# A change to a kernel

A Trainium2 kernel in raw Bass. Each change is traced through the code before it is run; then its result is given, and at the end why.

## The inputs

From the reference program:

~~~python
D_MODEL = 1024
BATCH = 1
SEQ = 512
DEPTH = 1
SSD_EXPAND = 2
D_INNER = SSD_EXPAND * D_MODEL
SSD_HEAD_DIM = 64
SSD_HEADS = D_INNER // SSD_HEAD_DIM
SSD_GROUPS = 4
SSD_HEADS_PER_GROUP = SSD_HEADS // SSD_GROUPS
D_STATE = 128
CONV_WIDTH = 4
CHUNK = 128
D_CONV = D_INNER + 2 * SSD_GROUPS * D_STATE
POOL_WIDTH = D_MODEL
POOL_WINDOWS = (2, 4, 8, 16)
POOL_GROUPS = len(POOL_WINDOWS)
POOL_GROUP_DIM = POOL_WIDTH // POOL_GROUPS
N_BRANCHES = 2
D_IN_PROJ = D_INNER + D_CONV + SSD_HEADS + POOL_WIDTH + N_BRANCHES * D_MODEL
N_EXPERTS = 32
TOP_K = 4
D_EXPERT = D_MODEL
SWIGLU_LIMIT = 7.0
SWIGLU_ALPHA = 1.702
MOE_BLOCK = 128
D_PLE = 256
EPS = 1e-6
kernel_name = "hybrid_ssd_pool_moe_block"
_drawn_inputs = setup_inputs
def setup_inputs(seed: int = 0) -> dict:
    key = jax.random.key(seed)
    ks = jax.random.split(key, 32)
    f32 = jnp.float32
    nrm = lambda k, shape, s: jax.random.normal(k, shape, f32) * s
    gain = lambda k, shape: 1.0 + 0.02 * jax.random.normal(k, shape, f32)
    dt_init = jnp.exp(jax.random.uniform(ks[7], (DEPTH, SSD_HEADS), f32, np.log(1e-3), np.log(1e-1)))
    return {
        "x": nrm(ks[0], (BATCH, SEQ, D_MODEL), 1.0),
        "p": nrm(ks[1], (DEPTH, BATCH, SEQ, D_PLE), 1.0),
        "mix_norm_g": gain(ks[2], (DEPTH, D_MODEL)),
        "w_in": nrm(ks[3], (DEPTH, D_MODEL, D_IN_PROJ), D_MODEL ** -0.5),
        "conv_w": nrm(ks[4], (DEPTH, CONV_WIDTH, D_CONV), CONV_WIDTH ** -0.5),
        "conv_b": nrm(ks[5], (DEPTH, D_CONV), 0.02),
        "dt_bias": dt_init + jnp.log(-jnp.expm1(-dt_init)),
        "a_log": jnp.log(jax.random.uniform(ks[8], (DEPTH, SSD_HEADS), f32, 1.0, 16.0)),
        "d_skip": gain(ks[9], (DEPTH, SSD_HEADS)),
        "ssd_norm_g": gain(ks[10], (DEPTH, D_INNER)),
        "w_ssd_out": nrm(ks[11], (DEPTH, D_INNER, D_MODEL), D_INNER ** -0.5),
        "pool_w": nrm(ks[12], (DEPTH, POOL_GROUPS, POOL_GROUP_DIM, POOL_GROUP_DIM), POOL_GROUP_DIM ** -0.5),
        "pool_scale": gain(ks[13], (DEPTH, POOL_WIDTH)),
        "w_mix_out": nrm(ks[14], (DEPTH, D_MODEL, D_MODEL), D_MODEL ** -0.5),
        "ffn_norm_g": gain(ks[15], (DEPTH, D_MODEL)),
        "w_router": nrm(ks[16], (DEPTH, D_MODEL, N_EXPERTS), D_MODEL ** -0.5),
        "b_router": nrm(ks[17], (DEPTH, N_EXPERTS), 0.01),
        "w_gate_up": nrm(ks[18], (DEPTH, N_EXPERTS, D_MODEL, 2 * D_EXPERT), D_MODEL ** -0.5),
        "b_gate_up": nrm(ks[19], (DEPTH, N_EXPERTS, 2 * D_EXPERT), 0.02),
        "w_down": nrm(ks[20], (DEPTH, N_EXPERTS, D_EXPERT, D_MODEL), D_EXPERT ** -0.5),
        "b_down": nrm(ks[21], (DEPTH, N_EXPERTS, D_MODEL), 0.02),
        "ple_norm_g": gain(ks[22], (DEPTH, D_MODEL)),
        "w_ple_gate": nrm(ks[23], (DEPTH, D_MODEL, D_MODEL), D_MODEL ** -0.5),
        "w_ple_proj": nrm(ks[24], (DEPTH, D_PLE, D_MODEL), D_PLE ** -0.5),
        "final_norm_g": gain(ks[25], (D_MODEL,)),
    }
def setup_inputs(seed=0):
    import zlib
    import numpy as np
    out = dict(_drawn_inputs(seed))
    spreads = {}
    factors = {'d_skip': 3.636,
     'b_router': 3.105,
     'b_gate_up': 6.429,
     'b_down': 7.399,
     'ple_norm_g': 46.752,
     'final_norm_g': 7.863}
    for name, (base, spread) in spreads.items():
        noise = np.random.default_rng([zlib.crc32(name.encode()), seed]).standard_normal(out[name].shape)
        drawn = base * np.exp(spread * noise) if base else spread * noise
        out[name] = __import__('jax').numpy.asarray(drawn.astype(out[name].dtype))
    for name, factor in factors.items():
        out[name] = (out[name] * factor).astype(out[name].dtype)
    return out
~~~

## The kernel

This version passes the check below. Parts that the changes do not touch are left out, as marked.

~~~python
import math
import numpy as np
from contextlib import ExitStack
import concourse.bass as bass
from concourse import mybir
F32 = mybir.dt.float32
BF16 = mybir.dt.bfloat16
I32 = mybir.dt.int32
U32 = mybir.dt.uint32
F32R = mybir.dt.float32r
ACT = mybir.ActivationFunctionType
ALU = mybir.AluOpType
AX = mybir.AxisListType
P = 128
SEQ = 512
CH = SEQ // P
DM = 1024
KD = DM // P
DI = 2048
GR = 4
HG = 8
HEADS = GR * HG
HD = 64
GW = HG * HD
TAPS = 4
CT = 24
EPS = 1e-6
NE = 32
TOPK = 4
PASSES = SEQ // P
CHUNKS = 12
RING = 6
SPLIT = 3
UP, DN = 8, 4
ROWS = SEQ * TOPK
LIMIT, ALPHA = 7.0, 1.702
SILU_TOP = ALPHA * LIMIT / (1.0 + math.exp(-ALPHA * LIMIT))
# ... lines 38 to 44 left out
DPLE = 256
BIG = 1.0e30
LAST_ORDER = [(0, 0)] + [s for c in range(1, CH) for s in ((0, c), (1, c - 1))] + [(1, CH - 1)]
class Link:
    def __init__(self, eng, sem):
        self.eng, self.sem, self.n, self.base = eng, sem, 0, 0
    def __call__(self, ins):
        self.n += 1
        ins.then_inc(self.sem, 1)
        self.eng.wait_ge(self.sem, self.base + self.n)
# ... lines 55 to 68 left out
def fillers(g, c):
    if g + 1 < GR:
        n = g + 1
        return ([("X", n, 0), ("X", n, 1), ("X", n, 2)], [("X", n, 3), ("B", n), ("C", n)],
                [("Z", n, cc, 0) for cc in range(CH)], [("Z", n, cc, 1) for cc in range(CH)])[c]
    return [("U", c, 0), ("U", c, 1)] + ([("PO", c - 1, 0), ("PO", c - 1, 1)] if c else [])
def transpose_order():
    order = [("h", c, h) for c in range(CH) for h in range(2)] + [("par",), ("dt",)]
    for g in range(GR):
        order += [("xs", g, c) for c in range(CH)] + [("bt", g)]
        if g:
            order += [("y", g - 1, c) for c in range(CH)]
    order += [("y", GR - 1, c) for c in range(CH)]
    order += [("h2", c, h) for c in range(CH) for h in range(2)]
    return order
PROJ = {k: i for i, k in enumerate(projection_order())}
TRAN = {k: i for i, k in enumerate(transpose_order())}
CONV = [k for k in projection_order() if k[0] in "XBC"]
CONVN = {k: i for i, k in enumerate(CONV)}
def weight_order():
    order = [("Z", 0, 0), ("D",), ("X", 0, 0), ("X", 0, 1), ("BC", 0), ("Z", 0, 1)]
    for g in range(1, GR):
        order += [("X", g, 0), ("X", g, 1), ("BC", g), ("Z", g, 0), ("Z", g, 1)]
    order += [("U", c) for c in range(CH)]
    for q in range(4):
        order += [("GS", q), ("GP", q), ("SO", q, 0), ("SO", q, 1)]
    return order + [("M", i) for i in range(4)]
# ... lines 96 to 108 left out
MIX = weight_order()
MIXN = {k: i for i, k in enumerate(MIX)}
ENDS = {last_tile(k): i for i, k in enumerate(MIX) if k[0] != "M"}
RAWS, HIS = 3, 2
RAW_SLOT, HI_SLOT = [i % RAWS for i in range(len(MIX))], [i % HIS for i in range(len(MIX))]
RAW_PREV, HI_PREV = [i - RAWS for i in range(len(MIX))], [i - HIS for i in range(len(MIX))]
# ... lines 115 to 120 left out
DMAS = [2 if k[0] == "BC" else 1 for k in MIX]
RAW_COUNT = [16 * sum(DMAS[j] for j in range(i + 1) if RAW_SLOT[j] == RAW_SLOT[i]) for i in range(len(MIX))]
PASS_T = 2 * NE
def program(nc, x, p, mix_norm_g, w_in, conv_w, conv_b, dt_bias, a_log, d_skip, ssd_norm_g,
# ... lines 125 to 128 left out
    with ctx:
        top = [-(-nc.sbuf_base // 64) * 64]
        def here(name, shape, dt):
            off = top[0]
            top[0] = -(-(off + int(np.prod(shape[1:])) * mybir.dt.size(dt)) // 64) * 64
            assert top[0] <= nc.sbuf_usable_end, name
            return nc.alloc_sbuf_tensor_at(name, shape, dt, offset=off)
        def sem(name):
            return ctx.enter_context(nc.semaphore(name))
# ... lines 138 to 140 left out
        ones = here("ones", [P, P], F32)
# ... lines 142 to 148 left out
        bparts = here("bparts", [3 * NE, 3 * DM], BF16)
# ... lines 150 to 159 left out
        yrs = here("yrs", [P, 4 * GR], F32)
# ... lines 161 to 171 left out
        KB = 1024
# ... lines 173 to 237 left out
        gmix = here("gmix", [P, DM], F32)
# ... lines 239 to 253 left out
        X = here("X", [P, CH, DM], F32)
        top[0] = pooled_off
        braw = here("braw", [3 * NE, 3 * DM], F32)
        praw1 = here("praw1", [P, P], F32)
        praw2 = here("praw2", [32, P], F32)
# ... lines 259 to 296 left out
        gu_ps = ctx.enter_context(nc.psum_tensor("gu_ps", [P, 2 * DM], F32))
        et_ps = ctx.enter_context(nc.psum_tensor("et_ps", [P, DM], F32))
        dn_ps = ctx.enter_context(nc.psum_tensor("dn_ps", [P, DM], F32))
# ... lines 300 to 304 left out
        acum_rows = nc.dram_tensor("acum_rows", [HEADS, SEQ], F32, kind="Internal").ap()
        x1_rows = nc.dram_tensor("x1_rows", [SEQ, DM], F32, kind="Internal").ap()
        h_rows = nc.dram_tensor("h_rows", [SEQ, DM], F32, kind="Internal").ap()
        y_rows = nc.dram_tensor("y_rows", [ROWS, DM], F32, kind="Internal").ap()
        yT_rows = nc.dram_tensor("yT_rows", [GR - 1, P, 4 * SEQ], F32, kind="Internal").ap()
# ... lines 310 to 316 left out
        par_loaded, bias_loaded, gain_loaded = sem("par_loaded"), sem("bias_loaded"), sem("gain_loaded")
        p_loaded, x_again, gmix_loaded = sem("p_loaded"), sem("x_again"), sem("gmix_loaded")
# ... lines 319 to 328 left out
        pool_step, dve_step, act_step = sem("pool_step"), sem("dve_step"), sem("act_step")
# ... lines 330 to 368 left out
        def wait_proj(eng, key):
            eng.wait_ge(proj_done, PROJ[key] + 1)
        def free_proj(ins, key):
            return ins.then_inc(pfree[PROJ[key] % 2], 1)
        def wait_proj_read(eng, key):
            eng.wait_ge(pfree[PROJ[key] % 2], PROJ[key] // 2 + 1)
        def wait_tran(eng, key):
            eng.wait_ge(tran_done, TRAN[key] + 1)
        def free_tran(ins, key):
            return ins.then_inc(tfree[TRAN[key] % 2], 1)
        def wait_tran_read(eng, key):
            eng.wait_ge(tfree[TRAN[key] % 2], TRAN[key] // 2 + 1)
        def pb(key):
            return pbank[PROJ[key] % 2]
        def tb(key):
            return tbank[TRAN[key] % 2]
        def alone(eng):
            eng.sem_inc(passed[eng.engine], 1)
        def conv_dst(key):
            g = key[1]
            return {"X": lambda: xsT[:, key[2], :], "B": lambda: bT[g % 2][:, :],
                    "C": lambda: cT[g % 2][:, :]}[key[0]]()
        def conv_tile(key):
            g = key[1]
            return {"X": 4 * g + (key[2] if len(key) > 2 else 0), "B": 16 + g, "C": 20 + g}[key[0]]
        def chunk_at(j, e, i):
            return j * NE * CHUNKS + e * CHUNKS + UP + i
        def raw_loaded(j, e, i):
            return (j * (NE * CHUNKS // RING) + e * (CHUNKS // RING) + (UP + i) // RING + 1) * 16
        def passes(eng):
            with eng.Fori(1, PASSES) as j:
                rows = eng.value_load(maxcount[0:1, 0:1], min_val=0, max_val=SEQ)
                with eng.If(rows > j * P):
                    yield j
                eng.nop()
        @block.sync
        def _(sp):
            for c in range(CH):
                sp.dma_start(xin[:, c, :], x_v[:, c, :]).then_inc(x_loaded[c], 16)
            sp.dma_start(gmix[:, :], mix_norm_g[0].partition_broadcast(P)).then_inc(gmix_loaded, 16)
            def load(n):
                chunk, slot = MIX[n], RAW_SLOT[n]
                kind, a, raw = chunk[0], chunk[-1], w_raw[RAW_SLOT[n]]
                cols = {"Z": Z0 + 512 * (chunk[1] if n else 0) + 256 * a, "X": X0 + 512 * chunk[1] + 256 * a,
                        "U": U0 + 256 * a, "GS": GS0 + 256 * a, "GP": GP0 + 256 * a}.get(kind) if kind != "D" else DT0
                if kind == "D":
                    sp.dma_start(raw[:, 0:KD * P].rearrange("p (k f) -> p k f", k=KD), win_v[:, :, DT0:DT0 + P]
                                 ).then_inc(w_loaded[slot], 16)
                elif kind == "BC":
                    v = raw[:, :].rearrange("p (k s f) -> p s k f", k=KD, s=2)
                    sp.dma_start(v[:, 0], win_v[:, :, B0 + a * P:B0 + a * P + P]).then_inc(w_loaded[slot], 16)
                    sp.dma_start(v[:, 1], win_v[:, :, C0 + a * P:C0 + a * P + P]).then_inc(w_loaded[slot], 16)
                elif kind == "SO":
                    col = (2 * chunk[1] + a) * P
                    sp.dma_start(raw[:, :].rearrange("p (k f) -> p k f", k=2 * KD), wso_v[:, :, col:col + P]
                                 ).then_inc(w_loaded[slot], 16)
                elif kind == "M":
                    sp.dma_start(raw[:, :].rearrange("p (k f) -> p k f", k=KD), wmo_v[:, :, 256 * a:256 * a + 256]
                                 ).then_inc(w_loaded[slot], 16)
                else:
                    sp.dma_start(raw[:, :].rearrange("p (k f) -> p k f", k=KD), win_v[:, :, cols:cols + 256]
                                 ).then_inc(w_loaded[slot], 16)
            def spill(g):
                for c in (CH - 2, CH - 1):
                    wait_tran_read(sp, ("y", g, c))
                sp.dma_start(yT_rows[g], yT_raw[:, 3 * 4:4 * 4, :].rearrange("p k t -> p (k t)")).then_inc(y_spilled, 16)
            def pool_weights(c):
                if c:
                    wait_proj(sp, ("PO", c - 1, 1))
                sp.dma_start(pw[:, :, :], pool_w[0, c].rearrange("(i p) o -> p i o", p=P)).then_inc(pw_loaded, 16)
            load(0)
            for dst, src in ((praw1[0:8, :], mix_norm_g[0]), (praw1[8:104, :], conv_w[0].rearrange("t f -> (t f)")),
                             (praw1[104:128, :], conv_b[0]), (praw2[0:8, :], pool_scale[0]),
                             (praw2[8:24, :], ssd_norm_g[0]), (praw2[24:32, :], ple_norm_g[0])):
                sp.dma_start(dst, src.rearrange("(r q) -> r q", q=P)).then_inc(par_loaded, 16)
            for dst, src in ((dtb, dt_bias), (aexp, a_log), (dsk, d_skip), (brt, b_router)):
                sp.dma_start(dst[:, :], src[0].partition_broadcast(P)).then_inc(par_loaded, 16)
            load(1)
            load(2)
            sp.dma_start(wr[:, :, :], w_router[0].rearrange("(k p) e -> p k e", p=P)).then_inc(par_loaded, 16)
            for m in range(3):
                rows = slice(m * NE, m * NE + NE)
                sp.dma_start(braw[rows, 0:2 * DM], b_gate_up[0]).then_inc(bias_loaded, 16)
                sp.dma_start(braw[rows, 2 * DM:], b_down[0]).then_inc(bias_loaded, 16)
            for n in range(RAWS, len(MIX)):
                chunk = MIX[n]
# ... lines 455 to 476 left out
            wait_proj(sp, ("SO", 3, 1))
            sp.dma_start(fgain[:, :], ffn_norm_g[0].partition_broadcast(P)).then_inc(gain_loaded, 16)
            def gate_up(j, e, i, of, k):
                slot = (UP + i) % RING
                sp.wait_ge(lo_done, chunk_at(j, e, i) + 1)
                src = w_gate_up[0, bass.ds(of, 1), k * P:k * P + P, :].rearrange("o p f -> (o p) f")
                sp.dma_start(ring[slot][:, :], src).then_inc(e_loaded[slot], 16)
            def down(j, e, i, of, r):
                slot = (UP + i) % RING
                sp.wait_ge(lo_done, chunk_at(j, e, i) + 1)
                src = w_down[0, bass.ds(of, 1), 2 * r * P:(2 * r + 2) * P, :].rearrange("o (k p) f -> (o p) k f", p=P)
                sp.dma_start(ring[slot][:, :].rearrange("p (k f) -> p k f", k=2), src).then_inc(e_loaded[slot], 16)
            def weights(j, ahead=0):
                for k in range(ahead, UP):
                    gate_up(j, 0, k - UP, 0, k)
                with sp.Fori(0, NE - 1) as e:
                    for k in range(UP):
                        gate_up(j, e, k, e + 1, k)
                    for r in range(DN):
                        down(j, e, UP + r, e, r)
                for r in range(DN):
                    down(j, NE - 1, r, NE - 1, r)
                sp.wait_ge(lo_done, (j + 1) * NE * CHUNKS + RING)
                alone(sp)
# ... lines 501 to 513 left out
            for c in range(CH):
                sp.dma_start(x2[c][:, :], x1_rows[c * P:c * P + P, :]).then_inc(x2_loaded[c], 16)
            sp.dma_start(ogain[:, :], final_norm_g.partition_broadcast(P)).then_inc(ogain_loaded, 16)
            sp.wait_ge(moe_end, 1)
            for c in range(CH):
                rows = y_rows[c * ROWS // CH:(c + 1) * ROWS // CH, :].rearrange("(p k) d -> p k d", k=TOPK)
                for k in range(TOPK):
                    sp.dma_start(yr[c][:, k, :], rows[:, k, :]).then_inc(yr_loaded[c][k], 16)
            for c in range(CH):
                sp.wait_ge(o_done, c + 1)
# ... lines 524 to 527 left out
        def _(pool):
# ... lines 529 to 537 left out
            step(g.affine_select(out=strict[:], in_=strict[:], compare_op=ALU.is_ge, fill=0.0, base=-1,
                                 pattern=[[1, P]], channel_multiplier=-1))
            for m in range(3):
                step(g.affine_select(out=sel[:], in_=sel[:], compare_op=ALU.not_equal, fill=1.0,
                                     base=-NE * m, pattern=[[-1, NE]], channel_multiplier=1))
            iot = lambda o, pat, **k: step(g.iota(o, pat, allow_small_or_imprecise_dtypes=True, **k))
            iot(slotrow[:], [[1, P]], base=0, channel_multiplier=0)
            iot(erow[:], [[1, NE]], base=0, channel_multiplier=0)
            iot(krow[:], [[1, TOPK]], base=0, channel_multiplier=0)
            iot(invc[:], [[1, 16]], base=1, channel_multiplier=0)
            for c in range(CH):
                iot(tokv[:, c, :, 0], [[0, NE]], base=0, channel_multiplier=1)
                iot(tokv[:, c, :, 1], [[0, NE]], base=P * c, channel_multiplier=0)
            pool.sem_inc(consts_done, 1)
            pool.wait_ge(bias_loaded, 16 * 6)
            step(g.tensor_scalar(braw[:, DM:2 * DM], braw[:, DM:2 * DM], 1.0, None, ALU.add))
            for rows in (3 * NE, 2 * NE, NE):
                step(g.tensor_copy(bparts[0:rows, :], braw[0:rows, :]))
                if rows > NE:
                    step(g.tensor_tensor(braw[0:rows, :], braw[0:rows, :], bparts[0:rows, :], ALU.subtract))
            def row_load(s):
                gg, c = divmod(s, CH)
                if s >= 2:
                    pool.wait_ge(seg_done, s - 1)
                pool.dma_start(arow[s % 2][:, :, :],
                               acum_rows[gg * HG:gg * HG + HG, c * P:c * P + P].partition_broadcast(P)
                               ).then_inc(arow_loaded[s % 2], 16)
            pool.wait_ge(acum_stored, 16)
            row_load(0)
            row_load(1)
            pool.wait_ge(acum_exp, 3)
            for s in range(GR * CH):
                gg, c = divmod(s, CH)
                hs = slice(gg * HG, gg * HG + HG)
                pool.wait_ge(seg_done, s + 1)
                g.affine_select(out=seg[s % 2][:], in_=seg[s % 2][:], compare_op=ALU.is_ge, fill=-BIG, base=0,
# ... lines 574 to 601 left out
            def gather(m, col, steps):
                if not (isinstance(m, int) and m == 0):
                    pool.wait_ge(xg_loaded, 16 * m)
                    alone(pool)
                g.tensor_copy(icur[:, :], col).then_inc(idx_done, 1)
                pool.wait_ge(idx_done, steps)
                alone(pool)
                g.indirect_dma_start(out=xg[:, :], out_offset=None, in_=h_rows,
                                     in_offset=bass.IndirectOffsetOnAxis(ap=icur[:, 0:1], axis=0),
                                     bounds_check=SEQ - 1, oob_is_err=False
                                     ).then_inc(xg_loaded, 16)
            def scatter(n, col, steps):
                pool.wait_ge(y_evac, n + 2)
                alone(pool)
                g.tensor_copy(dcur[:, :], col).then_inc(idx_done, 1)
                pool.wait_ge(idx_done, steps)
                alone(pool)
                g.indirect_dma_start(out=y_rows, out_offset=bass.IndirectOffsetOnAxis(ap=dcur[:, 0:1], axis=0),
                                     in_=y_sb[:, :], in_offset=None, bounds_check=ROWS - 1,
                                     oob_is_err=False
                                     ).then_inc(y_stored, 16)
                pool.wait_ge(y_stored, 16 * n + 16)
                pool.sem_inc(y_free, 1)
# ... lines 625 to 649 left out
        def _(act):
            a = nc.scalar
            step = Link(act, act_step)
            def mix_high(n):
                size = KD * P if MIX[n][0] == "D" else 2 * DM
                act.wait_ge(w_loaded[RAW_SLOT[n]], RAW_COUNT[n])
                if HI_PREV[n] >= 0:
                    wait_proj(act, last_tile(MIX[HI_PREV[n]]))
                a.activation(w_hi[HI_SLOT[n]][:, 0:size], w_raw[RAW_SLOT[n]][:, 0:size], ACT.Copy).then_inc(w_high, 1)
            def ahead(key):
                if key in ENDS:
                    mix_high(ENDS[key] + HIS)
            def turned_h(c):
                for h in range(2):
                    key = ("h", c, h)
                    wait_tran(act, key)
                    a.activation(hT_h[:, 4 * h:4 * h + 4, c * P:c * P + P],
                                 tb(key)[:, :].rearrange("p (k t) -> p k t", k=4), ACT.Copy).then_inc(h_high, 1)
            for c in range(CH):
                act.wait_ge(x_loaded[c], 16)
                a.activation(xn[:, c, :], xin[:, c, :], ACT.Square, accum_out=ss[:, c:c + 1]).then_inc(x_squares, 1)
                act.wait_ge(ms_done, c + 1)
                a.activation(rstd[:, c:c + 1], rstd[:, c:c + 1], ACT.Sqrt).then_inc(x_sqrt, 1)
                if c:
                    turned_h(c - 1)
            mix_high(0)
            turned_h(CH - 1)
            wait_tran(act, ("par",))
            step(a.activation(par1[:, :], tb(("par",))[:, 0:P], ACT.Copy))
            free_tran(a.activation(par2[:, :], tb(("par",))[:, P:P + 32], ACT.Copy), ("par",))
            mix_high(1)
            step(a.activation(aexp[:, :], aexp[:, :], ACT.Exp))
            def silu(key):
                wait_proj_read(act, key)
                a.activation(conv_dst(key), acc[CONVN[key] % 2][:, :], ACT.Silu).then_inc(silu_done, 1)
            def tiles(keys):
                waiting = None
                for key in keys:
                    wait_proj(act, key)
                    if key[0] == "Z":
                        free_proj(a.activation(zs[key[1] % 2][:, key[2], 256 * key[3]:256 * key[3] + 256],
                                               pb(key)[:, 0:256], ACT.Silu), key)
# ... lines 692 to 717 left out
            def pool_out(key):
                if key[2] == 0:
                    return
                for i in range(2):
                    m = 2 * key[1] + i
                    free_proj(a.activation(pooled[:, m, :], pb((key[0], key[1], i))[:, :], ACT.Copy,
                                           scale=par2[:, m:m + 1]), (key[0], key[1], i))
# ... lines 725 to 741 left out
            def squares(s):
                gg, c = divmod(s, CH)
                act.wait_ge(y_done, s + 1)
                if s:
                    act.wait_ge(y_squares, s)
                a.activation(junk_y[:, :], zs[gg % 2][:, c, :], ACT.Square,
                             accum_out=yss[:, s:s + 1]).then_inc(y_squares, 1)
            def y_root(gg):
                act.wait_ge(y_ms, gg + 1)
                a.activation(yrs[:, 4 * gg:4 * gg + 4], yrs[:, 4 * gg:4 * gg + 4], ACT.Sqrt).then_inc(y_sqrt, 1)
            for gg in range(GR):
                for c in range(CH):
# ... lines 754 to 771 left out
            def turned_y(g):
                if g < GR - 1:
                    act.wait_ge(yT_loaded[g], 16)
                else:
                    for c in (CH - 2, CH - 1):
                        wait_tran_read(act, ("y", g, c))
                a.activation(yT_h[:, 4 * g:4 * g + 4, :], yT_raw[:, 4 * g:4 * g + 4, :], ACT.Copy).then_inc(yT_high, 1)
            def gates(kind, q, i):
                key = (kind, q, i)
                wait_proj(act, key)
                if q:
                    act.wait_ge(merged, 2 * q)
                free_proj(a.activation(gsig[(kind == "GP") * 2 + i][:, :], pb(key)[:, :], ACT.Sigmoid), key)
            def merged_high(m):
                act.wait_ge(merged, m + 1)
                a.activation(mT_h[:, m, :], mT_raw[:, m, :], ACT.Copy).then_inc(m_high, 1)
# ... lines 788 to 817 left out
            for c in range(CH):
# ... lines 819 to 821 left out
                act.wait_ge(ms_done, CH + c + 1)
                a.activation(rstd[:, c:c + 1], rstd[:, c:c + 1], ACT.Sqrt).then_inc(x1_sqrt, 1)
                if c >= 2:
                    act.wait_ge(logits_mm, c - 1)
# ... lines 826 to 836 left out
            def turned_high(t, dst, scale=1.0):
                act.wait_ge(et_done, t + 1)
                a.activation(dst[:, :, :], et_ps[:, :].rearrange("p (k t) -> p k t", k=KD), ACT.Copy, scale=scale
                             ).then_inc(et_hi, 1)
            def high(j, e, i):
                at, s = chunk_at(j, e, i), UP + i
                act.wait_ge(e_loaded[s % RING], raw_loaded(j, e, i))
                act.wait_ge(chunk_used, at + CHUNKS - SPLIT + 1)
                a.activation(split_h[s % SPLIT][:, :], ring[s % RING][:, :], ACT.Copy).then_inc(hi_done, 1)
            def gate(j, e, i, n):
                act.wait_ge(chunk_used, chunk_at(j, e, i) + CHUNKS + 1)
                act.wait_ge(act_done, n + 1)
                a.activation(silu_sb[:, :], gu_ps[:, 0:DM], ACT.Silu, scale=ALPHA).then_inc(silu_gate, 1)
            def y_out(j, e, i, n):
                act.wait_ge(chunk_used, chunk_at(j, e, i) + CHUNKS + 1)
                act.wait_ge(y_free, n + 1)
                a.activation(y_sb[:, :], dn_ps[:, :], ACT.Copy).then_inc(y_evac, 1)
# ... lines 854 to 898 left out
            for n, (part, c) in enumerate(LAST_ORDER):
# ... lines 900 to 907 left out
                act.wait_ge(f_ms, n + 1)
                a.activation(rstd[:, c:c + 1], rstd[:, c:c + 1], ACT.Sqrt).then_inc(f_sqrt, 1)
        @block.vector
        def _(dve):
            v = nc.vector
            step = Link(dve, dve_step)
            def mean_eps(dst, src, n):
                return v.tensor_scalar(dst, src, 1.0 / n, EPS, ALU.mult, ALU.add)
            def mix_low(n):
                size = KD * P if MIX[n][0] == "D" else 2 * DM
                dve.wait_ge(w_high, n + 1)
                v.tensor_tensor(w_lo[RAW_SLOT[n]][:, 0:size], w_raw[RAW_SLOT[n]][:, 0:size],
                                w_hi[HI_SLOT[n]][:, 0:size].bitcast(F32), ALU.subtract).then_inc(w_low, 1)
            def ahead(key):
                if key in ENDS:
                    mix_low(ENDS[key] + HIS)
            def turned_l(c):
                for h in range(2):
                    key = ("h", c, h)
                    dve.wait_ge(h_high, 2 * c + h + 1)
                    at = (slice(None), slice(4 * h, 4 * h + 4), slice(c * P, c * P + P))
                    free_tran(v.tensor_tensor(hT_l[at], tb(key)[:, :].rearrange("p (k t) -> p k t", k=4),
                                              hT_h[at].bitcast(F32), ALU.subtract), key)
            dve.wait_ge(gmix_loaded, 16)
            for c in range(CH):
                r = rstd[:, c:c + 1]
                dve.wait_ge(x_squares, c + 1)
                mean_eps(r, ss[:, c:c + 1], DM).then_inc(ms_done, 1)
                dve.wait_ge(x_sqrt, c + 1)
                step(v.reciprocal(r, r))
                v.scalar_tensor_tensor(xn[:, c, :], xin[:, c, :], r, gmix[:, :], ALU.mult, ALU.mult).then_inc(xn_done, 1)
                if c:
                    turned_l(c - 1)
            mix_low(0)
            turned_l(CH - 1)
            dve.wait_ge(consts_done, 1)
            step(v.reciprocal(invc[:, :], invc[:, :]))
            mix_low(1)
            wait_tran_read(dve, ("par",))
            def scaled(key, dst, gains):
                wait_tran(dve, key)
                free_tran(v.tensor_tensor(dst, tb(key)[:, :].rearrange("p (k t) -> p k t", k=4),
                                          gains.unsqueeze(2).to_broadcast([P, 4, P]), ALU.mult), key)
            def convolve(key):
                n, a = conv_tile(key), acc[CONVN[key] % 2]
                dve.wait_ge(acc_init, CONVN[key] + 1)
                for back in (1, 2, 3):
                    tap = 8 + (TAPS - 1 - back) * CT + n
                    o = v.scalar_tensor_tensor(a[:, back:], pb(key)[:, 0:SEQ - back], par1[:, tap:tap + 1],
                                               a[:, back:], ALU.mult, ALU.add)
                    if back < 3:
                        step(o)
                free_proj(o, key)
            def pool_mean(key):
                c, i = key[1:]
                m, width, s = 2 * c + i, 2 ** (c + 1), win[1 + c % 2]
                dve.wait_ge(win_sum, m + 1)
                step(v.scalar_tensor_tensor(pooled[:, m, :], s[:, 16:], 1.0 / width, win[0][:, 16:],
                                            ALU.mult, ALU.subtract))
                step(v.tensor_tensor(pooled[:, m, 0:width], s[:, 16:16 + width], invc[:, 0:width], ALU.mult))
                v.tensor_tensor(pooled[:, m, 0:width], pooled[:, m, 0:width], win[0][:, 16:16 + width],
                                ALU.subtract).then_inc(pooled_done, 1)
            def y_norm(gg):
                dve.wait_ge(y_squares, 4 * gg + 4)
                r = yrs[:, 4 * gg:4 * gg + 4]
                mean_eps(r, yss[:, 4 * gg:4 * gg + 4], GW).then_inc(y_ms, 1)
                dve.wait_ge(y_sqrt, gg + 1)
                step(v.reciprocal(r, r))
                for c in range(CH):
                    z = zs[gg % 2][:, c, :]
                    v.tensor_scalar(z, z, yrs[:, 4 * gg + c:4 * gg + c + 1], None, ALU.mult).then_inc(yn_done, 1)
            def y_out(gg):
                if gg:
                    dve.wait_ge(y_spilled, 16 * gg)
                for c in range(CH):
                    scaled(("y", gg, c), yT_raw[:, 12:16, c * P:c * P + P], par2[:, 8 + 4 * gg:12 + 4 * gg])
# ... lines 984 to 997 left out
            dve.wait_ge(dt_exp, 1)
            v.tensor_scalar(w[:], u[:], 1.0, None, ALU.add).then_inc(dt_dve, 1)
            convolve(("X", 0, 3))
            ahead(("X", 0, 3))
# ... lines 1002 to 1015 left out
            v.tensor_tensor(dstate[:], cb_ps[:, P:2 * P].rearrange("p (c h) -> p c h", c=CH), acum[:],
                            ALU.subtract).then_inc(acum_done, 1)
            heads = lambda t: t.rearrange("p (h d) -> p h d", h=HG)
            spread = lambda t, n: t.unsqueeze(2).to_broadcast([P, HG, n])
            dve.wait_ge(acum_exp, 3)
            ahead(("Z", 0, CH - 1, 1))
            for s in range(GR * CH):
# ... lines 1023 to 1025 left out
                v.tensor_tensor(seg[s % 2][:], arow[s % 2][:], spread(acum[:, c, hs], P),
                                ALU.subtract).then_inc(seg_done, 1)
                dve.wait_ge(decay_done, s + 1)
                dve.wait_ge(cb_done, s + 1)
# ... lines 1030 to 1054 left out
                if c < CH - 1:
# ... lines 1056 to 1058 left out
                    else:
                        step(v.tensor_tensor(heads(state[:, :]), heads(state[:, :]), spread(cdecay[:, c, hs], HD),
                                             ALU.mult))
                        v.tensor_tensor(state[:, :], state[:, :], st_ps[:, :], ALU.add).then_inc(state_done, 1)
            def turned_yl(g):
                dve.wait_ge(yT_high, g + 1)
                v.tensor_tensor(yT_l[:, 4 * g:4 * g + 4, :], yT_raw[:, 4 * g:4 * g + 4, :],
                                yT_h[:, 4 * g:4 * g + 4, :].bitcast(F32), ALU.subtract).then_inc(yT_low, 1)
            def pool_gate(m):
                wait_proj_read(dve, ("PO", m // 2, m % 2))
                wait_proj_read(dve, ("GP", m // 2, m % 2))
                v.tensor_tensor(mT_raw[:, m, :], pooled[:, m, :], gsig[2 + m % 2][:, :], ALU.mult).then_inc(mixed, 1)
            def merge(m):
                key = ("SO", m // 2, m % 2)
                gs = gsig[m % 2]
                wait_proj(dve, key)
                wait_proj_read(dve, ("GS", m // 2, m % 2))
                free_proj(v.tensor_tensor(gs[:, :], pb(key)[:, :], gs[:, :], ALU.mult), key)
                wait_proj_read(dve, key)
                dve.wait_ge(mixed, m + 1)
                v.tensor_tensor(mT_raw[:, m, :], mT_raw[:, m, :], gs[:, :], ALU.add).then_inc(merged, 1)
            def merged_low(m):
                dve.wait_ge(m_high, m + 1)
                v.tensor_tensor(mT_l[:, m, :], mT_raw[:, m, :], mT_h[:, m, :].bitcast(F32), ALU.subtract
                                ).then_inc(m_low, 1)
# ... lines 1084 to 1180 left out
            def up(j, e, i, n):
                dve.wait_ge(chunk_used, chunk_at(j, e, i) + CHUNKS + 1)
                v.tensor_scalar(up_sb[:, :], gu_ps[:, DM:], 1.0 + LIMIT, 1.0 - LIMIT, ALU.min, ALU.max
                                ).then_inc(up_read, 1)
                dve.wait_ge(up_read, n + 2)
                dve.wait_ge(silu_gate, n + 2)
                v.scalar_tensor_tensor(act_sb[:, :], silu_sb[:, :], SILU_TOP, up_sb[:, :], ALU.min, ALU.mult
                                       ).then_inc(act_done, 1)
            def low(j, e, i):
                at, s = chunk_at(j, e, i), UP + i
                dve.wait_ge(hi_done, at + 1)
                v.tensor_tensor(split_l[s % SPLIT][:, :], ring[s % RING][:, :], split_h[s % SPLIT][:, :].bitcast(F32),
                                ALU.subtract).then_inc(lo_done, 1)
            def turned_low(t, dst, high_part, scale=1.0):
                dve.wait_ge(et_hi, t + 1)
                v.scalar_tensor_tensor(dst[:, :, :], et_ps[:, :].rearrange("p (k t) -> p k t", k=KD), scale,
                                       high_part[:, :, :].bitcast(F32), ALU.mult, ALU.subtract).then_inc(et_free, 1)
            def one_pass(j):
                t0, n0 = j * PASS_T, j * NE
# ... lines 1200 to 1211 left out
                def expert(e, more):
                    up(j, e, UP - 1, n0 + e + 1)
                    low(j, e, 10)
                    low(j, e, 11)
                    if more:
                        turned_low(t0 + 3 + e * 2, xgT_l, xgT_h)
                    for i in range(12, 15 + more):
                        low(j, e, i)
                    turned_low(t0 + 4 + e * 2 - (not more), actT_l, actT_h, 1.0 / ALPHA)
                    for i in range(16, 22) if more else (15,):
                        low(j, e, i)
# ... lines 1223 to 1230 left out
            for j in passes(dve):
                dve.wait_ge(y_free, j * NE + 1)
                v.tensor_scalar(rankm[:], rankm[:], float(-P), None, ALU.add).then_inc(slot_step, 1)
                dve.wait_ge(slot_step, j * (per_slots + 1))
                alone(dve)
# ... lines 1236 to 1238 left out
            dve.wait_ge(ogain_loaded, 16)
            def root(c, k):
                r = rstd[:, c:c + 1]
                dve.wait_ge(f_squares, k)
                mean_eps(r, ss[:, c:c + 1], DM).then_inc(f_ms, 1)
                dve.wait_ge(f_sqrt, k)
                step(v.reciprocal(r, r))
                return r
            for n, (part, c) in enumerate(LAST_ORDER):
                xx = x2[c][:, :]
                if part == 0:
# ... lines 1250 to 1256 left out
                    r = root(c, n + 1)
                    v.tensor_scalar(h3[c % 2][:, :], xx, r, None, ALU.mult).then_inc(h3_done, 1)
                    for h in range(2):
                        dve.wait_ge(ft_done, 2 * c + h + 1)
# ... lines 1261 to 1267 left out
                step(v.tensor_tensor(gate, gate, pp[:, c, :], ALU.mult))
                v.tensor_tensor(xx, xx, gate, ALU.add).then_inc(x3_done, 1)
                r = root(c, n + 1)
                if c >= 2:
# ... lines 1272 to 1274 left out
        def _(pe):
            t = nc.tensor
            def tile(key, parts):
                i = PROJ[key]
                if i >= 2:
                    pe.wait_ge(pfree[i % 2], i // 2)
                for n, (a, b) in enumerate(parts):
                    o = t.matmul(pb(key)[:, :], a, b, start=n == 0, stop=n == len(parts) - 1)
                o.then_inc(proj_done, 1)
            def tile3(key, parts, cols=slice(0, 512), first=True, last=True):
                i = PROJ[key]
                if i >= 2 and first:
                    pe.wait_ge(pfree[i % 2], i // 2)
                for n, (sh, sl, mh, ml) in enumerate(parts):
                    o = t.matmul(pb(key)[:, cols], sh, mh, start=n == 0, stop=False)
                    o = t.matmul(pb(key)[:, cols], sh, ml, start=False, stop=False)
                    o = t.matmul(pb(key)[:, cols], sl, mh, start=False, stop=n == len(parts) - 1)
                if last:
                    o.then_inc(proj_done, 1)
            def split(chunk):
                n = MIXN[chunk]
                pe.wait_ge(w_low, n + 1)
                return w_hi[HI_SLOT[n]], w_lo[RAW_SLOT[n]]
            def turned(key, blocks):
                i = TRAN[key]
                if i >= 2:
                    pe.wait_ge(tfree[i % 2], i // 2)
                for n, b in enumerate(blocks):
                    r, w = b.shape
                    o = t.transpose(tb(key)[0:w, n * P:n * P + r], b, ident[0:r, 0:r])
                o.then_inc(tran_done, 1)
            pe.wait_ge(consts_done, 1)
            for c in range(CH):
                pe.wait_ge(xn_done, c + 1)
                for h in range(2):
                    turned(("h", c, h), [xn[:, c, (4 * h + k) * P:(4 * h + k + 1) * P] for k in range(4)])
            pe.wait_ge(par_loaded, 16 * 11)
            turned(("par",), [praw1[:, :], praw2[:, :]])
            def columns(chunk, at, width):
                hi, lo = split(chunk)
                wide = P if chunk[0] in ("D", "SO") else 256
                part = lambda w: w[:, 0:(KD * P if chunk[0] == "D" else 2 * DM)].rearrange(
                    "p (k f) -> p k f", f=wide)[:, :, at:at + width]
                return part(hi), part(lo)
            def project(key):
                kind, a = key[0], key[1] if len(key) > 1 else 0
                if kind == "Z":
                    c, h = key[2:]
                    wh, wl = columns(("Z", a, h), 0, 256)
                    ts = slice(c * P, c * P + P)
                    tile3(key, [(hT_h[:, k, ts], hT_l[:, k, ts], wh[:, k, :], wl[:, k, :]) for k in range(KD)],
                          slice(0, 256))
                    return
                if kind == "PO":
                    if key[2] == 0:
                        pe.wait_ge(pw_loaded, 16 * a + 16)
                        pe.wait_ge(pooled_done, 2 * a + 2)
                    tile(key, [(pw[:, k, key[2] * P:key[2] * P + P], pooled[:, 2 * a + k, :]) for k in range(2)])
                    return
                chunk, at = {"dt": lambda: (("D",), 0), "X": lambda: (("X", a, key[2] // 2), key[2] % 2),
                             "B": lambda: (("BC", a), 0), "C": lambda: (("BC", a), 1), "U": lambda: (("U", a), key[2]),
                             "GS": lambda: (("GS", a), key[2]), "GP": lambda: (("GP", a), key[2])}[kind]()
                wh, wl = columns(chunk, at * P, P)
                tile3(key, [(wh[:, k, :], wl[:, k, :], hT_h[:, k, :], hT_l[:, k, :]) for k in range(KD)])
            order = projection_order()
            for c in range(CH):
                for h in range(2):
                    wait_tran_read(pe, ("h", c, h))
                project(("Z", 0, c, 0))
            for key in (("dt",), ("X", 0, 0), ("X", 0, 1)):
                project(key)
            wait_proj_read(pe, ("dt",))
            turned(("dt",), [acumT[:, c * P:c * P + P] for c in range(CH)])
            for key in (("X", 0, 2), ("X", 0, 3), ("B", 0), ("C", 0)):
                project(key)
            pe.wait_ge(dta_done, 1)
            flat = dta[:, :, :].rearrange("p c h -> p (c h)")
            t.matmul(cb_ps[:, 0:P], upper[:, :], flat, start=True, stop=True)
            t.matmul(cb_ps[:, P:2 * P], ones[:, :], flat, start=True, stop=True).then_inc(acum_mm, 1)
            for c in range(CH):
                o = t.matmul(yo_ps[0:HEADS, c * P:c * P + P], dta[:, c, :], upper[:, :], start=True, stop=True)
            o.then_inc(acum_mm, 1)
            for c in range(CH):
                project(("Z", 0, c, 1))
            pe.wait_ge(acum_exp, 3)
            pe.wait_ge(acumT_done, 1)
            for s in range(GR * CH):
                gg, c = divmod(s, CH)
                cs = slice(c * P, c * P + P)
                if c == 0:
                    pe.wait_ge(silu_done, 6 * gg + 6)
# ... lines 1366 to 1408 left out
            def mix_out(c):
                ts = slice(c * P, c * P + P)
                for h in range(2):
                    for i in range(2):
                        wh, wl = columns(("M", 2 * h + i), 0, 256)
                        pe.wait_ge(m_low, KD)
                        tile3(("MO", c, h), [(mT_h[:, k, ts], mT_l[:, k, ts], wh[:, k, :], wl[:, k, :]) for k in range(KD)],
                              slice(256 * i, 256 * i + 256), i == 0, i == 1)
# ... lines 1417 to 1437 left out
            def turn(t_n, blocks):
                pe.wait_ge(et_free, t_n + 1)
                for k in range(KD):
                    o = t.transpose(et_ps[:, k * P:k * P + P], blocks[:, k * P:k * P + P], ident[:, :])
                o.then_inc(et_done, 1)
            def bias(out, e, col):
                t.matmul(out, sel[:, bass.ds(e, 1)].to_broadcast([3 * NE, P]), bparts[:, col:col + 512],
                         start=True, stop=False)
            def gate_up(j, e, i, k):
                at, s = chunk_at(j, e, i), (UP + i) % SPLIT
                pe.wait_ge(hi_done, at + 1)
                for x in (xgT_h, xgT_l):
                    for b in range(4):
                        t.matmul(gu_ps[:, b * 512:b * 512 + 512], x[:, k, :], split_h[s][:, b * 512:b * 512 + 512],
                                 start=False, stop=False)
                pe.wait_ge(lo_done, at + RING + 1)
                for b in range(4):
                    o = t.matmul(gu_ps[:, b * 512:b * 512 + 512], xgT_h[:, k, :], split_l[s][:, b * 512:b * 512 + 512],
                                 start=False, stop=k == KD - 1)
                o.then_inc(chunk_used, 1)
            def down(j, e, i, r):
                at, s = chunk_at(j, e, i), (UP + i) % SPLIT
                pe.wait_ge(hi_done, at + 1)
                for k in range(2):
                    for x in (actT_h, actT_l):
                        for b in range(2):
                            t.matmul(dn_ps[:, b * 512:b * 512 + 512], x[:, 2 * r + k, :],
                                     split_h[s][:, k * DM + b * 512:k * DM + b * 512 + 512], start=False, stop=False)
                pe.wait_ge(lo_done, at + RING + 1)
                for k in range(2):
                    for b in range(2):
# ... lines 1469 to 1472 left out
            def rows_in(t_n, m):
                pe.wait_ge(xg_loaded, 16 * m + 16)
                turn(t_n, xg)
            def gate_up_bias(n, e):
                pe.wait_ge(up_read, n + 1)
                pe.wait_ge(silu_gate, n + 1)
                for b in range(4):
                    bias(gu_ps[:, b * 512:b * 512 + 512], e, b * 512)
            def down_bias(n, e):
                pe.wait_ge(y_evac, n + 1)
                for b in range(2):
                    bias(dn_ps[:, b * 512:b * 512 + 512], e, 2 * DM + b * 512)
            def act_in(t_n, n):
                pe.wait_ge(act_done, n + 2)
                turn(t_n, act_sb)
# ... lines 1488 to 1571 left out
def kernel(**inputs):
# ... lines 1573 to 1576 left out
    for name in ("x", "p", "mix_norm_g", "w_in", "conv_w", "conv_b", "dt_bias", "a_log", "d_skip", "ssd_norm_g",
# ... lines 1578 to 1582 left out
        args.append(nc.dram_tensor(f"in_{name}", a.shape, mybir.dt.from_np(a.dtype), kind="ExternalInput").ap())
    args.append(nc.dram_tensor("out_x", (1, SEQ, DM), F32, kind="ExternalOutput").ap())
# ... lines 1585 to 1588 left out
~~~

## The check

Each version is built for the chip and then run in the instruction-level simulator with its race detector on. The run must end, and the outputs must be finite and agree with the reference within bounds. A version can fail by a data race, a semaphore race, a deadlock, NaN or inf, wrong values, a read of memory that it has not written, or a refusal by the build. The simulator fills memory that was never written with NaN and refuses most reads of bytes that still belong to an earlier tile.

## Change 1, to the kernel above

~~~diff
--- before.py
+++ after.py
@@ -404,8 +404,9 @@
         @block.sync
         def _(sp):
             for c in range(CH):
+                if c == 2:
+                    sp.dma_start(gmix[:, :], mix_norm_g[0].partition_broadcast(P)).then_inc(gmix_loaded, 16)
                 sp.dma_start(xin[:, c, :], x_v[:, c, :]).then_inc(x_loaded[c], 16)
-            sp.dma_start(gmix[:, :], mix_norm_g[0].partition_broadcast(P)).then_inc(gmix_loaded, 16)
             def load(n):
                 chunk, slot = MIX[n], RAW_SLOT[n]
                 kind, a, raw = chunk[0], chunk[-1], w_raw[RAW_SLOT[n]]
@@ -550,11 +551,14 @@
                 iot(tokv[:, c, :, 1], [[0, NE]], base=P * c, channel_multiplier=0)
             pool.sem_inc(consts_done, 1)
             pool.wait_ge(bias_loaded, 16 * 6)
-            step(g.tensor_scalar(braw[:, DM:2 * DM], braw[:, DM:2 * DM], 1.0, None, ALU.add))
-            for rows in (3 * NE, 2 * NE, NE):
-                step(g.tensor_copy(bparts[0:rows, :], braw[0:rows, :]))
-                if rows > NE:
-                    step(g.tensor_tensor(braw[0:rows, :], braw[0:rows, :], bparts[0:rows, :], ALU.subtract))
+            for at in range(0, bparts.shape[1], 512):
+                cols = slice(at, at + 512)
+                if DM <= at < 2 * DM:
+                    step(g.tensor_scalar(braw[:, cols], braw[:, cols], 1.0, None, ALU.add))
+                for rows in (3 * NE, 2 * NE, NE):
+                    step(g.tensor_copy(bparts[0:rows, cols], braw[0:rows, cols]))
+                    if rows > NE:
+                        step(g.tensor_tensor(braw[0:rows, cols], braw[0:rows, cols], bparts[0:rows, cols], ALU.subtract))
             def row_load(s):
                 gg, c = divmod(s, CH)
                 if s >= 2:
@@ -665,15 +669,23 @@
                     wait_tran(act, key)
                     a.activation(hT_h[:, 4 * h:4 * h + 4, c * P:c * P + P],
                                  tb(key)[:, :].rearrange("p (k t) -> p k t", k=4), ACT.Copy).then_inc(h_high, 1)
-            for c in range(CH):
+            def square(c):
                 act.wait_ge(x_loaded[c], 16)
                 a.activation(xn[:, c, :], xin[:, c, :], ACT.Square, accum_out=ss[:, c:c + 1]).then_inc(x_squares, 1)
+            def root(c):
                 act.wait_ge(ms_done, c + 1)
                 a.activation(rstd[:, c:c + 1], rstd[:, c:c + 1], ACT.Sqrt).then_inc(x_sqrt, 1)
-                if c:
-                    turned_h(c - 1)
+            act.wait_ge(pool_step, 4)
+            a.activation(yrs[:, 0:1], ones[:, 0:1], ACT.Sqrt)
+            square(0)
+            for c in range(1, CH):
+                square(c)
+                root(c - 1)
+            turned_h(0)
+            root(CH - 1)
             mix_high(0)
-            turned_h(CH - 1)
+            for c in range(1, CH):
+                turned_h(c)
             wait_tran(act, ("par",))
             step(a.activation(par1[:, :], tb(("par",))[:, 0:P], ACT.Copy))
             free_tran(a.activation(par2[:, :], tb(("par",))[:, P:P + 32], ACT.Copy), ("par",))
@@ -928,18 +940,20 @@
                     at = (slice(None), slice(4 * h, 4 * h + 4), slice(c * P, c * P + P))
                     free_tran(v.tensor_tensor(hT_l[at], tb(key)[:, :].rearrange("p (k t) -> p k t", k=4),
                                               hT_h[at].bitcast(F32), ALU.subtract), key)
-            dve.wait_ge(gmix_loaded, 16)
             for c in range(CH):
                 r = rstd[:, c:c + 1]
                 dve.wait_ge(x_squares, c + 1)
                 mean_eps(r, ss[:, c:c + 1], DM).then_inc(ms_done, 1)
                 dve.wait_ge(x_sqrt, c + 1)
                 step(v.reciprocal(r, r))
+                if c == 0:
+                    dve.wait_ge(gmix_loaded, 16)
                 v.scalar_tensor_tensor(xn[:, c, :], xin[:, c, :], r, gmix[:, :], ALU.mult, ALU.mult).then_inc(xn_done, 1)
-                if c:
-                    turned_l(c - 1)
+                if c == CH - 1:
+                    turned_l(0)
             mix_low(0)
-            turned_l(CH - 1)
+            for c in range(1, CH):
+                turned_l(c)
             dve.wait_ge(consts_done, 1)
             step(v.reciprocal(invc[:, :], invc[:, :]))
             mix_low(1)
@@ -1308,8 +1322,6 @@
                 pe.wait_ge(xn_done, c + 1)
                 for h in range(2):
                     turned(("h", c, h), [xn[:, c, (4 * h + k) * P:(4 * h + k + 1) * P] for k in range(4)])
-            pe.wait_ge(par_loaded, 16 * 11)
-            turned(("par",), [praw1[:, :], praw2[:, :]])
             def columns(chunk, at, width):
                 hi, lo = split(chunk)
                 wide = P if chunk[0] in ("D", "SO") else 256
@@ -1341,6 +1353,11 @@
                 for h in range(2):
                     wait_tran_read(pe, ("h", c, h))
                 project(("Z", 0, c, 0))
+                if c == 1:
+                    for h in range(2):
+                        wait_tran_read(pe, ("h", CH - 1, h))
+                    pe.wait_ge(par_loaded, 16 * 11)
+                    turned(("par",), [praw1[:, :], praw2[:, :]])
             for key in (("dt",), ("X", 0, 0), ("X", 0, 1)):
                 project(key)
             wait_proj_read(pe, ("dt",))
~~~

### Trace

1. Hunks in order.
   - SP: the `gmix` DMA (`gmix_loaded`) moves between the `xin` loads of chunks 1 and 2.
   - Pool: the `braw`/`bparts` split runs per 512 columns, which changes the count on `pool_step`.
   - ACT: new `square`, `root`; a new wait `pool_step >= 4`; a new Sqrt from `ones[:, 0:1]` to `yrs[:, 0:1]`; `turned_h` and `mix_high(0)` reordered.
   - DVE: the `gmix_loaded` wait moves inside c == 0; `turned_l(0)` moves to c == 3, and 1..3 after `mix_low(0)`.
   - PE: `par` moves from before the first projection to after `project(("Z", 0, 1, 0))`, with added waits on the (h, 3) reads.

2. gmix. The only printed reader is `v.scalar_tensor_tensor(xn[:, c, :], xin[:, c, :], r, gmix[:, :], ...)`. At c = 0 it follows `dve.wait_ge(gmix_loaded, 16)`, and c = 1..3 follow it in the DVE program. One DMA gives 16. SP has no wait in this section, so moving the DMA blocks nothing.

3. Pool ranges. `bparts.shape[1]` is 3072, so `at` = 0, 512, 1024, 1536, 2048, 2560. The last slice ends at 3072. The add of 1.0 covers 1024 and 1536, which is exactly DM:2*DM.
   - At 0: copy rows 0:96, subtract 0:96, copy 0:64, subtract 0:64, copy 0:32. The final parts are first residual level for 64:96 ... to be exact, rows 64:96 keep the high part, 32:64 the second, 0:32 the third, as before.
   - Every column is independent, so the values match the old ones. Each instruction passes through `step`, whose `wait_ge` follows its increment.
   - Each operand starts at partition 0, in SBUF, as GpSimd allows.

4. Pool counts. The old section had 1 + 5 = 6 steps, the new one has 2 + 6 * 5 = 32. Does a wait depend on that? `Link` counts `self.n` itself. The only printed outside wait on `pool_step` is the new one for 4, which is reached long before this section. Column slicing leaves the order against `row_load` and the pooling work intact, because all of it is later in the Pool program; `braw` shares bytes with the pooled region only behind that.

5. The new wait and Sqrt. Is `ones` written by the fourth Pool step? Lines 529 to 537 hold the first steps and are left out, so the position of its write is unseen. `Link` makes step n complete before n + 1 issues, so value 4 means the first four are complete. If `ones` is among them, the read is ordered. No printed line contradicts that. These Pool steps have no visible dependence on ACT, so no cycle appears.

6. The Sqrt's write. It has no increment, and DVE later writes the same bytes in `mean_eps(r, yss[:, 4 * gg:4 * gg + 4], GW)` at gg = 0. That one follows `dve.wait_ge(y_squares, 4)`, raised by ACT instructions issued much later. The Trainium skill's PSUM page states that ScalarE's queue is strict FIFO and that engine-attached updates fire on completion. A whole series of later ACT instructions, some waiting on DVE and PE results, lies between. `yrs` has its own `here` allocation, and column 0 is overwritten before any use of its value. This is one [P, 1] fp32 input and output, legal on ACT.

7. Square and root handshakes.
   - ACT runs square 0, square 1, root 0, square 2, root 1, square 3, root 2, turned_h(0), root 3.
   - DVE at c = 0 needs `x_squares` 1, gives `ms_done` 1, needs `x_sqrt` 1; ACT root 0 needs `ms_done` 1. At c = 2, `x_squares` 3 comes before root 1, and root 2 needs `ms_done` 3. At c = 3, `x_squares` 4 has come, DVE gives `ms_done` 4, root 3 gives `x_sqrt` 4.
   - Could ACT's Square scratch overwrite normalized data? Square c writes `xn[:, c, :]` before raising `x_squares`, and DVE writes that same chunk only after `x_squares >= c + 1`. The squares that now run ahead touch other chunks.

8. turned_h(0) sits before root 3. It needs `tran_done` 1 and 2. PE gives these for indices 0 and 1 after `xn_done` 1, with no `tfree` wait since i < 2. DVE produced `xn_done` 1 after root 0. So ACT passes and raises `h_high` to 2, then root 3 runs. DVE finishes c = 3 and `turned_l(0)` sees `h_high` 1 and 2, making both `tfree` equal 1.

9. Middle and last transposes. PE at c = 1 has i = 2, 3 and needs `tfree >= 1`; it stalls until step 8, while DVE's xn work goes on without it.
   - DVE then waits `w_high` 1 in `mix_low(0)`. ACT runs `mix_high(0)` after root 3; `HI_PREV[0]` = -2 gives no projection wait and `load(0)` is already issued.
   - ACT turned_h(1) needs `tran_done` 4, DVE turned_l(1) needs `h_high` 4 and gives `tfree` 2; PE c = 2 needs 2. The last has i = 6, 7, `tfree >= 3`, and ends with both at 4. `w_low` is 1 before these. No cycle forms.

10. Moved `par`. ACT blocks on `wait_tran(act, ("par",))`, `tran_done >= 9`, before any Z tile is freed. PE first projects Z c = 0 and c = 1. These need `w_low >= 1`, given. `projection_order` is partly unseen, but PE's printed projections begin with these two and `proj_done` counts them in issue order, so they are indices 0 and 1, and `if i >= 2 and first` asks for no `pfree`. Z c = 2 would need ACT, and it comes after `par`. The insertion at c == 1 is thus the latest place that fits.

11. The insertion itself. `wait_tran_read(pe, ("h", 3, h))` asks 6 // 2 + 1 = 4 and 7 // 2 + 1 = 4, which turned_l(3) gives. `par` is i = 8, bank 0, `tfree[0] >= 4`, consistent. `par_loaded` 176 needs 6 + 4 + 1 = 11 DMAs, all issued before SP's n >= 3 loads. ACT's par2 copy gives `tfree[0]` = 5, which is what DVE waits for. The later PE waits for c = 2, 3 ask at most 4 and are already satisfied, so ACT's increment cannot stand in for a missing DVE one.

12. Around it. DVE `mix_low(1)` needs `w_high` 2 from `mix_high(1)`, which follows `par`; PE asks for `w_low` 2 only at `("dt",)`, later. `praw1` and `praw2` overlay the pooled area. DVE writes `pooled` only in later pooling, after the `par` read wait and many projections, so the later PE read stays ahead. Z c = 0 reads chunk 0 of `hT_h`/`hT_l`, covered by `tfree` 1; the full-width `dt` projection comes after all four chunks.

13. Weighing. The handshakes form no cycle and each moved read keeps its wait. The riskiest new access is the read of `ones[:, 0:1]`, guarded by `act.wait_ge(pool_step, 4)`, whose sufficiency rests on unseen steps; if short, it would be a race or an unwritten read. The `yrs` write is closed by DVE's `y_squares` wait. The forecast is that the version passes.

Verdict before the run: it passes the check (chance of passing: 86 in 100).

### Result

The version passed the check. It also gave the right result on a Trainium2 chip.

## Why change 1 passed

A near version deadlocked:

~~~text
DeadlockException: Deadlock detected!
simulate(): machine quiescent with 46 timeline(s) still parked — deadlock:
  core 0 I-1469: parked on SemWait { wait: SyncWait { sync_type: semaphore, id: 134, ant_name: Some("tran_done"), wait_mode: sem_ge_imm, wait_value: Some(9), wait_reg: None }, receive_overhead_ns: 8 }
  core 0 I-239: parked on SemWait { wait: SyncWait { sync_type: semaphore, id: 131, ant_name: Some("proj_done"), wait_mode: sem_ge_imm, wait_value: Some(4), wait_reg: None }, receive_overhead_ns: 0 }
[cut]
~~~

From that version to this one:

~~~diff
--- before.py
+++ after.py
@@ -1354,5 +1354,5 @@
                     wait_tran_read(pe, ("h", c, h))
                 project(("Z", 0, c, 0))
-                if c == CH - 2:
+                if c == 1:
                     for h in range(2):
                         wait_tran_read(pe, ("h", CH - 1, h))
~~~

The tightest place is where PE issues the `par` transpose. ACT blocks on `wait_tran(act, ("par",))`, `tran_done` 9, and frees Z tiles only afterwards, in `tiles`. `tile3` waits `pe.wait_ge(pfree[i % 2], i // 2)` when `i >= 2`, so PE can issue two projections before ACT frees one. The line `if c == 1:` puts `par` right after those two, Z chunks 0 and 1.

In the near version the line is `if c == CH - 2:`, that is c == 2. PE must then first issue Z chunk 2, index 2, which needs `pfree[0]` at 1. That increment comes from ACT's read of Z chunk 0, after `par`. PE waits for ACT and ACT for PE. The message shows `tran_done` parked at `Some(9)`, the eight h transposes plus `par`. It also shows `proj_done` parked at `Some(4)`, likely a wait for Z chunk 3, whose owner is not named; the PE wait on `pfree` is in the cut part or not shown.

The added waits on `("h", CH - 1, h)` ask `tfree` 4, which `turned_l(3)` gives without `par`. The deciding rule, two projection banks freed by ACT after `par`, comes from the code.

The trace in hindsight. The forecast was right. Step 10 decided it: Z chunks 0 and 1 need no `pfree`, Z chunk 2 does, and c == 1 is "the latest place that fits", which the near version's deadlock bears out. Recounts of `pool_step` (6 before, 32 after), `par_loaded` 176 and `tfree` 4 and 5 hold. 

Steps 4 and 5 rested on left-out Pool lines: that no unseen wait depends on the step count, and that `ones` is written within the first four steps. Step 10 leaned on `projection_order`. The race-checked pass settles these for the simulator, and the chip run gave the right result.

To carry over. When a transpose that another engine waits for, freeing banks only afterwards, is moved later among projections that rotate through two banks, count how many projections can issue before that engine frees its first bank, and place the transpose no later than that.
